# A change to a kernel

A Trainium2 kernel in Tile. Each change is traced through the code before it is run; then its result is given, and at the end why.

## The inputs

From the reference program:

~~~python
D_MODEL = 1024
BATCH = 1
SEQ = 256
DEPTH = 1
M_HEADS = 4
M_HEAD_DIM = 128
M_WIDTH = M_HEADS * M_HEAD_DIM
M_CHUNK = 128
CONV_WIDTH = 4
N_HEADS = 8
N_KV_GROUPS = 2
N_REP = N_HEADS // N_KV_GROUPS
N_HEAD_DIM = 64
N_WIDTH = N_HEADS * N_HEAD_DIM
N_KV_WIDTH = N_KV_GROUPS * N_HEAD_DIM
CMP_BLOCK = 32
CMP_STRIDE = 16
CMP_HIDDEN = 2 * N_HEAD_DIM
SEL_BLOCK = 64
SEL_TOPK = 16
WINDOW = 512
NSA_Q_BLOCK = 64
REL_BUCKETS = 32
REL_MAX_DIST = 1024
N_BRANCH = 2
BRANCH_WIDTH = 512
D_FF = -(-8 * D_MODEL // (3 * 256)) * 256
RMS_EPS = 1e-6
BIG = 1e9
IN_SIZES = (M_WIDTH, M_WIDTH, M_WIDTH, M_WIDTH, M_HEADS, M_HEADS,
            N_WIDTH, 6 * N_KV_WIDTH, 3 * N_HEADS, N_BRANCH * D_MODEL)
D_IN_TOTAL = sum(IN_SIZES)
MEM_LEN = 256
EPS = 1e-6
GLA_HEADS = 4
GLA_DK = D_MODEL // 8
GLA_DV = D_MODEL // 4
GLA_GATE_RANK = 16
GLA_GATE_TEMP = 16.0
GLA_CHUNK = 64
DSA_HEADS = 8
DSA_KV_HEADS = 2
DSA_HEAD_DIM = 128
IDX_HEADS = 8
IDX_DIM = 64
IDX_TOPK_MAX = 256
Q_BLOCK = 128
def setup_inputs(seed=0):
    out = dict(first_inputs(seed))
    for name, value in second_inputs(seed + 1).items():
        if name != "x":
            out[name + "_2"] = value
    return out
def setup_inputs(seed=0):
    import zlib
    import numpy as np
    out = dict(_drawn_inputs(seed))
    spreads = {}
    factors = {'g_mlstm_head': 5.229,
     'g_mem_2': 8.0,
     'b_gla_a2_2': 3.368,
     'gla_norm_2': 45.553,
     'dsa_q_norm_2': 38.992,
     'dsa_k_norm_2': 35.07,
     'idx_k_norm_2': 19.335,
     'mem_q_norm_2': 8.0,
     'mem_k_norm_2': 8.0,
     'b_r1_2': 64.0,
     'b_r2_2': 48.096,
     'g_ffn_2': 8.0}
    for name, (base, spread) in spreads.items():
        noise = np.random.default_rng([zlib.crc32(name.encode()), seed]).standard_normal(out[name].shape)
        drawn = base * np.exp(spread * noise) if base else spread * noise
        out[name] = jnp.asarray(drawn.astype(out[name].dtype))
    for name, factor in factors.items():
        out[name] = (out[name] * factor).astype(out[name].dtype)
    return out
~~~

## The kernel

This version passes the check below. Parts that the changes do not touch are left out, as marked.

~~~python
import math
from contextlib import ExitStack
import concourse.bass as bass
import concourse.tile as tile
from concourse import mybir
from concourse._compat import with_exitstack
F32 = mybir.dt.float32
F16 = mybir.dt.float16
I32 = mybir.dt.int32
AF = mybir.ActivationFunctionType
OP = mybir.AluOpType
AX = mybir.AxisListType
PSUM = bass.MemoryType.PSUM
DRAM = bass.MemoryType.DRAM
T = 256
D = 1024
# ... lines 17 to 19 left out
SW = 512.0
SX = 16.0
# ... lines 22 to 26 left out
DX = 1.0 / (SW * SX)
# ... lines 28 to 31 left out
for _name, _k in (('g_mix', 8), ('g_ffn', 8), ('g_final', 8), ('g_mix2', 8), ('g_mem', 8), ('g_ffn2', 8),
                  ('b_nq', 4), ('b_kv', 4), ('b_qk', 8), ('b_mo', 4), ('b_merge', 16), ('conv', 32),
# ... lines 34 to 38 left out
ROWS = {'vsw': (0, 256), 'sm': (256, 32), 'fg': (288, 4), 'r': (292, 20)}
# ... lines 40 to 42 left out
        self.cm, self.bufs = pool, bufs
# ... lines 44 to 48 left out
    def tile(self, shape, dt, name, tag=None, bufs=None):
        kw = {}
        if tag is not None:
            kw["tag"] = tag
        if bufs or tag in self.bufs:
            kw["bufs"] = bufs or self.bufs[tag]
        return self.pool.tile(shape, dt, name=name, **kw)
OUT_SHAPE = (T, D)
@with_exitstack
def trunk_kernel(ctx, tc, ap, off, dump=None):
    nc = tc.nc
    V, S, PE, G = nc.vector, nc.scalar, nc.tensor, nc.gpsimd
    if dump is None:
        dump = lambda name, t: None
    const = ctx.enter_context(tc.tile_pool(name="const", bufs=1))
    wraw = ctx.enter_context(tc.tile_pool(name="wraw", bufs=3))
    wsp = ctx.enter_context(tc.tile_pool(name="wsp", bufs=3))
    act = ctx.enter_context(tc.tile_pool(name="act", bufs=1))
    gpool = ctx.enter_context(tc.tile_pool(name="gpool", bufs=2))
    wk = ctx.enter_context(TagPool(tc.tile_pool(name="wk", bufs=2), {"w1k": 7, "w2k": 4, "wh": 6}))
    sm = ctx.enter_context(tc.tile_pool(name="sm", bufs=2))
    pmm = ctx.enter_context(tc.tile_pool(name="pmm", bufs=2, space=PSUM))
# ... lines 71 to 73 left out
    def mm_ps():
        return pmm.tile([128, 512], F32, name="mm_ps")
    def at_ps():
        return pat.tile([128, 512], F32, name="at_ps")
    def sm_ps():
        return psm.tile([128, 512], F32, name="sm_ps")
    cols = const.tile([128, NCOL], F32, name="cols")
    nc.sync.dma_start(out=cols, in_=ap['cols'])
    memT = act.tile([128, 8, T], F32, name="memT", tag="R2")
    xT = act.tile([128, 8, T], F32, name="xT", tag="R1")
    rows = const.tile([128, NROW], F32, name="rows")
    def col(name, i=0, n=1):
        o = COLS[name][0] + i
        return cols[:, o:o + n]
    def row(name):
        o, n = ROWS[name]
        return rows[:, o:o + n]
    ident = const.tile([128, 128], F32, name="ident")
    ones = const.tile([128, 128], F32, name="ones")
    V.memset(ones, 1.0)
    G.affine_select(out=ident, in_=ones, pattern=[[1, 128]], compare_op=OP.is_equal, fill=0.0, base=0,
                    channel_multiplier=-1)
    cneg = const.tile([128, 128], F32, name="cneg")
    V.memset(cneg, 0.0)
    G.affine_select(out=cneg, in_=cneg, pattern=[[-1, 128]], compare_op=OP.is_ge, fill=NEG, base=0,
                    channel_multiplier=1)
    cpos = const.tile([128, 128], F32, name="cpos")
    V.memset(cpos, 0.0)
    G.affine_select(out=cpos, in_=cpos, pattern=[[1, 128]], compare_op=OP.is_ge, fill=-NEG, base=0,
                    channel_multiplier=-1)
    cbd = const.tile([128, 128], F32, name="cbd")
    G.affine_select(out=cbd, in_=ones, pattern=[[1, 128]], compare_op=OP.is_ge, fill=0.0, base=0,
                    channel_multiplier=-1)
    V.memset(cbd[0:64, 64:128], 0.0)
    rst = const.tile([128, T], F32, name="rst")
# ... lines 109 to 111 left out
    ident16 = const.tile([128, 128], F16, name="ident16")
    V.tensor_copy(ident16, ident)
    ones16 = const.tile([128, 128], F16, name="ones16")
    V.memset(ones16, 1.0)
    triu = const.tile([128, 128], F16, name="triu")
    G.affine_select(out=triu, in_=ones16, pattern=[[1, 128]], compare_op=OP.is_gt, fill=0.0, base=0,
                    channel_multiplier=-1)
    iota1 = const.tile([128, CAP], F32, name="iota1")
    G.iota(iota1, pattern=[[1, CAP]], base=1, channel_multiplier=0, allow_small_or_imprecise_dtypes=True)
    desc4 = const.tile([128, 2, 4], F32, name="desc4")
    G.iota(desc4, pattern=[[0, 2], [-1, 4]], base=4, channel_multiplier=0, allow_small_or_imprecise_dtypes=True)
    bd4 = const.tile([128, 4], F32, name="bd4")
# ... lines 124 to 127 left out
    def load_raw(name, c, slot=None, parts=1):
        o, nb = off[name]
        b0 = 16 * c
        n = min(16, nb - b0)
        if slot is None:
            raw = wraw.tile([128, 2048], F32, name="raw")
        else:
            raw = act.tile([128, 2048], F32, name="raw_" + slot, tag=slot)
        m = n * 128 // parts
        for i in range(parts):
            src = bass.AP(tensor=ws.tensor, offset=ws.offset + (o + b0) * 16384 + i * m,
                          ap=[[n * 128, 128], [1, m]])
            nc.sync.dma_start(out=raw[:, i * m:i * m + m], in_=src)
        return raw, n
    def wchunk(name, c, slot=None, rslot=None, parts=1, after=()):
        raw, n = load_raw(name, c, rslot, parts)
        if slot is None:
            hl = wsp.tile([128, 2, 2048], F16, name="whl")
        else:
            hl = act.tile([128, 2, 2048], F16, name="whl_" + slot, tag=slot)
        hi, lo = hl[:, 0], hl[:, 1]
        m = n * 128 // parts
        with ExitStack() as st:
          for i in after:
            st.enter_context(tc.issue_after(i.ins))
          for i in range(parts):
            p = slice(i * m, i * m + m)
            S.activation(out=hi[:, p], in_=raw[:, p], func=AF.Copy, scale=SW)
            V.scalar_tensor_tensor(lo[:, p], raw[:, p], SW, hi[:, p], op0=OP.mult, op1=OP.subtract)
        return hi, lo, n
    class Blocks:
        def __init__(self, name, c=0):
            self.name, self.c, self.cur, self.i = name, c, None, 0
        def next(self):
            if self.cur is None or self.i == self.cur[2]:
                self.cur = wchunk(self.name, self.c)
                self.c += 1
                self.i = 0
            s = slice(self.i * 128, self.i * 128 + 128)
            self.i += 1
            return self.cur[0][:, s], self.cur[1][:, s]
    def mtile(out, blk, x, k0, nk, first=True, last=True):
        xh, xl = x
        for k in range(nk):
            wh, wl = blk.next()
            PE.matmul(out, wh, xh[:, k0 + k], start=first and k == 0, stop=False)
            PE.matmul(out, wh, xl[:, k0 + k], start=False, stop=False)
            PE.matmul(out, wl, xh[:, k0 + k], start=False, stop=last and k == nk - 1)
    def mtiles(out, blk, xs, nk):
        for i in range(0, nk, 8):
            mtile(out, blk, xs[i // 8], 0, min(8, nk - i), first=i == 0, last=i + 8 >= nk)
    def projB(name, c, x, w=None):
        hi, lo, n = w or wchunk(name, c)
        w = n * 128 // 8
        hv = hi[:, :n * 128].rearrange("p (k c) -> p k c", k=8)
        lv = lo[:, :n * 128].rearrange("p (k c) -> p k c", k=8)
        xh, xl = x
        ps = mm_ps().rearrange("p (a c) -> p a c", a=2)
        for a in range(2):
            ts = slice(a * 128, a * 128 + 128)
            for k in range(8):
                PE.matmul(ps[:, a, :w], xh[:, k, ts], hv[:, k], start=k == 0, stop=False)
                PE.matmul(ps[:, a, :w], xh[:, k, ts], lv[:, k], start=False, stop=False)
                PE.matmul(ps[:, a, :w], xl[:, k, ts], hv[:, k], start=False, stop=k == 7)
        return ps[:, :, :w]
    def small_proj(wh, wl, c0, n, x):
        xh, xl = x
        ps = sm_ps()[:, :2 * n].rearrange("p (a c) -> p a c", a=2)
        for a in range(2):
            ts = slice(a * 128, a * 128 + 128)
            for k in range(8):
                h, l = wh[:, k, c0:c0 + n], wl[:, k, c0:c0 + n]
                PE.matmul(ps[:, a], xh[:, k, ts], h, start=k == 0, stop=False)
                PE.matmul(ps[:, a], xh[:, k, ts], l, start=False, stop=False)
                PE.matmul(ps[:, a], xl[:, k, ts], h, start=False, stop=k == 7)
        return ps
    def rsqrt(x, n):
        y = sm.tile([128, 16], F32, name="rs_y")[:, :n]
        t = sm.tile([128, 16], F32, name="rs_t")[:, :n]
# ... lines 207 to 212 left out
    def bcast(ps, c, n=128):
        PE.transpose(ps, c.to_broadcast([n, 128]), ident[:n, :n])
    def colsum(ps, parts):
        for i, p in enumerate(parts):
            PE.matmul(ps, p, ones[:p.shape[0], 0:1], start=i == 0, stop=i == len(parts) - 1)
    def split(src, hi, lo, scale, eng=V):
        S.activation(out=hi, in_=src, func=AF.Copy, scale=scale)
# ... lines 220 to 240 left out
    class Sumsq:
        def __init__(self, eng, tag="kvc"):
            self.eng, self.acc, self.ps, self.tag = eng, None, at_ps()[:, :2], tag
        def add(self, src, m, g=None):
            if self.acc is None:
                sq = self.acc = act.tile([128, 2, T], F32, name="sqa", tag=self.tag)
            else:
                sq = wk.tile([128, 2, T], F32, name="sq", tag="w2k")
            if g is None:
                S.activation(out=sq, in_=src[:, m:m + 2], func=AF.Square)
            else:
                for k in range(2):
                    S.activation(out=sq[:, k], in_=src[:, m + k], func=AF.Square, scale=g[:, m + k:m + k + 1])
            acc = self.acc
            if 0 < m < 6:
                self.eng.tensor_tensor(out=acc, in0=acc, in1=sq, op=OP.add)
            if m == 4:
                self.eng.tensor_tensor(out=acc[:, 0], in0=acc[:, 0], in1=acc[:, 1], op=OP.add)
            if m == 6:
                V.tensor_tensor(sq[:, 0], sq[:, 0], sq[:, 1], op=OP.add)
                V.tensor_tensor(sq[:, 0], sq[:, 0], acc[:, 0], op=OP.add)
                for a in range(2):
                    colsum(self.ps[:, a:a + 1], [sq[:, 0, a * 128:a * 128 + 128]])
        def done(self):
            return self.ps
        def all(self, src):
            for m in range(0, 8, 2):
                self.add(src, m)
            return self.done()
    def mean_rsqrt(ps, n, inv):
        x = sm.tile([128, 16], F32, name="ms")[:, :n]
        V.tensor_scalar(x, ps, inv, EPS, op0=OP.mult, op1=OP.add)
        return rsqrt(x, n)
    def log_sigmoid(z, out, p, n):
        a = wk.tile([128, T], F32, name="ls_a", tag="w1k")[:p, :n]
        S.activation(out=a, in_=z, func=AF.Abs)
        S.activation(out=a, in_=a, func=AF.Exp, scale=-1.0)
        S.activation(out=a, in_=a, func=AF.Ln, bias=1.0)
        V.scalar_tensor_tensor(out, z, 0.0, a, op0=OP.min, op1=OP.subtract)
    gs = const.tile([128, 6, 8], F32, name="gs")
    V.tensor_scalar(gs.rearrange("p g k -> p (g k)"), cols[:, 0:48], SX, None, op0=OP.mult)
    G_MIX, G_FFN, G_FIN, G_MIX2, G_MEM, G_FFN2 = (gs[:, i] for i in range(6))
    V.tensor_tensor(G_MIX2, G_MIX2, col('g_final', 0, 8), op=OP.mult)
    w_first = wchunk('memv', 0, parts=2)
    for i in range(2):
        nc.sync.dma_start(out=memT[:, 4 * i:4 * i + 4], in_=ap['memT'][:, 4 * i:4 * i + 4])
    mh = pair("mh", 8, tag="MH")
    for k in range(8):
        S.activation(out=mh[0][:, k], in_=memT[:, k], func=AF.Copy, scale=G_MEM[:, k:k + 1])
# ... lines 290 to 308 stand in the diff
    split(smw[:, :, :56], smh, sml, SW)
    wrg = const.tile([128, 8, 20], F32, name="wrg")
    for k in range(8):
        V.tensor_scalar(wrg[:, k], smw[:, k, 56:], col('g_ffn2', k), None, op0=OP.mult)
    oh = wk.tile([128, 512], F32, name="oh", tag="w2k")
    tab = sm.tile([128, 8], F32, name="tab", bufs=1)
    V.memset(oh, 0.0)
    V.memset(tab, 0.0)
    nc.sync.dma_start(out=oh[:33, :384], in_=ap['onehot'])
    nc.sync.dma_start(out=tab[:32], in_=ap['rel'])
    V.memset(tab[32:33], NEG)
    pe_ = at_ps()
    PE.matmul(pe_[:8, :384], tab, oh[:, :384], start=True, stop=True)
    e8 = wk.tile([8, 384], F32, name="e8", tag="w2k")
    S.activation(out=e8, in_=pe_[:8, :384], func=AF.Copy, scale=8.0)
    edr = dram.tile([8, 384], F32, name="edr")
    G.dma_start(out=edr, in_=e8)
    bt = act.tile([128, 8, T], F32, name="bt", tag="Q8")
# ... lines 327 to 367 stand in the diff
        k2 = wk.tile([128, 3, 272], F32, name="k2", tag="prt")
        V.memset(k2, 0.0)
        nc.sync.dma_start(out=k2[:, 2, 0:32:2], in_=ap['pe'][j])
        G.dma_start(out=k2[0:64, 0, :T], in_=kvc[0:64, j])
# ... lines 372 to 377 stand in the diff
                      start=k == 0, stop=k == 15)
        z = sm.tile([128, 45], F32, name="cz").rearrange("p (g c) -> p g c", g=3)
        V.tensor_copy(z[:, 2, 0:1], ps[:, 2, 0:1])
        V.tensor_scalar(z[:, 0:2], ps[:, 0:2], z[:, 2, 0:1], None, op0=OP.add)
        th = sm.tile([128, 2, 15], F32, name="cth")
        S.activation(out=th, in_=z[:, 0:2], func=AF.Tanh, scale=0.5)
        if j == 0:
            hd = sm.tile([128, 2, 15], F32, name="chd")
            V.scalar_tensor_tensor(hd, th, 1.0, z[:, 0:2], op0=OP.add, op1=OP.mult)
# ... lines 387 to 393 stand in the diff
            for r_ in range(4):
                V.scalar_tensor_tensor(hr[:, :, r_, :15], th, 1.0, z[:, 0:2], op0=OP.add, op1=OP.mult)
            ps = sm_ps()
            for g in range(2):
                PE.matmul(ps[:, 64 * g:64 * g + 64], hr[:, g].rearrange("p r c -> p (r c)"), wc2[:, 1],
                          start=True, stop=True)
            vc0 = sm.tile([128, 128], F32, name="vc0")
            S.activation(out=vc0, in_=ps[:, :128], func=AF.Copy, scale=0.5)
# ... lines 402 to 420 stand in the diff
        V.tensor_tensor(z, z, mx[:, :, None].to_broadcast([128, 8, nb]), op=OP.subtract)
        S.activation(out=z, in_=z, func=AF.Exp, scale=0.125)
        sx = sm.tile([128, 8], F32, name="csx")
        V.tensor_reduce(out=sx, in_=z, axis=AX.X, op=OP.add)
        V.tensor_scalar(sx, sx, 1e-30, None, op0=OP.max)
        V.reciprocal(out=sx, in_=sx)
        V.tensor_tensor(sx, sx, ngt[:, a, 0:24:3], op=OP.mult)
        pc = wk.tile([128, 8, 32], F32, name="cpc", tag="w1k")
        V.memset(pc, 0.0)
        V.tensor_tensor(pc[:, :, :nb], z, sx[:, :, None].to_broadcast([128, 8, nb]), op=OP.mult)
        pt = sm_ps()
        for g in range(2):
            PE.transpose(pt[:, g * 128:g * 128 + 128], pc[:, 4 * g:4 * g + 4].rearrange("p h c -> p (h c)"), ident)
        V.tensor_copy(pct[:, :, a * 128:a * 128 + 128], pt[:, :T].rearrange("p (g i) -> p g i", g=2))
    y12 = pair("y12", 8, tag="Y")
    yn = (y12[0][:, 0:4], y12[1][:, 0:4])
    for r_ in range(4):
        po = pat.tile([128, 512], F32, name="at_ps")
        for g in range(2):
            h = 4 * g + r_
            gp = slice(64 * g, 64 * g + 64)
            zz = []
            for a in range(2):
                n = 128 * (a + 1)
                ps = at_ps()[:, :2 * n].rearrange("p (b j) -> p b j", b=2)
                PE.matmul(ps, nq[gp, r_, a * 128:a * 128 + 128], ksw[gp, :, :n], start=True, stop=True)
                z = wk.tile([128, 2, T], F32, name="az", tag="w2k")
                nm = sm.tile([128, 2], F32, name="anm")
                sx = sm.tile([128, 2], F32, name="asx")
                for b in range(2):
                    V.tensor_tensor_reduce(out=z[:, b, :n], in0=ps[:, b], in1=bt[:, h, n - 1::-1], scale=-0.125,
                                           scalar=3e38, op0=OP.add, op1=OP.min, accum_out=nm[:, b:b + 1])
                    S.activation(out=z[:, b, :n], in_=z[:, b, :n], func=AF.Exp, scale=-1.0, bias=nm[:, b:b + 1],
                                 accum_out=sx[:, b:b + 1])
                V.reciprocal(out=sx, in_=sx)
                V.tensor_tensor(sx, sx, ngt[:, a, 3 * h + 1:3 * h + 3], op=OP.mult)
                for b in range(2):
                    V.tensor_scalar(z[:, b, :n], z[:, b, :n], sx[:, b:b + 1], None, op0=OP.mult)
                zz.append(z)
# ... lines 460 to 466 left out
            PE.matmul(po[gp, :T], vcb[:, g, r_], pct[:, g], start=True, stop=False)
            for b in range(2):
                vv = vsw[:, :, b * 128 + 64 * g:b * 128 + 64 * g + 64]
                PE.matmul(po[gp, :T], vv[:, 0], prt[:, b, 0:2].rearrange("p c j -> p (c j)"), start=False, stop=False)
                PE.matmul(po[gp, 128:T], vv[:, 1], prt[:, b, 2], start=False, stop=b == 1)
        split(po[:, :T], yn[0][:, r_], yn[1][:, r_], SX)
    dump('yn', yn[0])
    xp = act.tile([128, 8, T + 3], F32, name="xp", tag="K8")
    V.memset(xp[:, :, 0:3], 0.0)
    blk = Blocks('qk')
    for m in range(0, 8, 2):
        ps = mm_ps()
        for j in range(2):
            mtile(ps[:, j * T:j * T + T], blk, u, 0, 8)
        for j in range(2):
            S.activation(out=xp[:, m + j, 3:], in_=ps[:, j * T:j * T + T], func=AF.Identity, scale=DX,
                         bias=col('b_qk', m + j))
# ... lines 484 to 486 left out
    G.dma_start(out=mvrow, in_=bass.AP(tensor=r_ap.tensor, offset=r_ap.offset, ap=[[0, 128], [1, 512]]))
    for c in range(2):
        ps = projB('mv', c, u)
        for a in range(2):
            V.scalar_tensor_tensor(mv[:, a, c * T:c * T + T], ps[:, a], DX, mvrow[:, c * T:c * T + T],
# ... lines 492 to 494 left out
    blk = Blocks('mo')
    bo2 = const.tile([128, 4], F32, name="bo2")
    V.tensor_scalar(bo2, col('b_mo', 0, 4), 0.5, None, op0=OP.mult)
    for m in range(0, 4, 2):
        ps = mm_ps()
        for j in range(2):
            mtile(ps[:, j * T:j * T + T], blk, u, 0, 8)
        for j in range(2):
            S.activation(out=tho[:, m + j], in_=ps[:, j * T:j * T + T], func=AF.Tanh, scale=0.5 * DX,
                         bias=bo2[:, m + j:m + j + 1])
    kap = 0.25 * 128 ** -0.5
    cw = const.tile([128, 4, 8], F32, name="cw")
    V.tensor_copy(cw, col('conv', 0, 32).rearrange("p (j m) -> p j m", j=4))
    V.tensor_scalar(cw[:, :, 4:8], cw[:, :, 4:8], kap, None, op0=OP.mult)
    qk = xp[:, :, 3:]
    for m in range(8):
# ... lines 511 to 515 left out
        S.activation(out=th, in_=cv, func=AF.Tanh, scale=0.5 if m < 4 else 0.5 / kap)
        V.scalar_tensor_tensor(qk[:, m], th, 1.0, cv, op0=OP.add, op1=OP.mult)
    dump('qk', qk)
    gr = act.tile([4, 6, T], F32, name="gr", tag="R2")
    ps = sm_ps()
    for q in range(2):
        for a in range(2):
            PE.transpose(ps[:4, q * T + a * 128:q * T + a * 128 + 128], smx[:, a, 4 * q:4 * q + 4], ident)
# ... lines 524 to 528 left out
    for a in range(2):
        s = slice(a * 128, a * 128 + 128)
        V.tensor_tensor_scan(out=bc[:, s], data0=one4, data1=lf[:, s], initial=0.0, op0=OP.mult, op1=OP.add)
    V.tensor_tensor(gg_, gr[:, 0], bc, op=OP.subtract)
    m1 = sm.tile([4, 2], F32, name="m1")
    V.tensor_tensor_scan(out=mp[:, :128], data0=one4, data1=gg_[:, :128], initial=0.0, op0=OP.mult, op1=OP.max)
    V.tensor_tensor(m1[:, 0:1], bc[:, 127:128], mp[:, 127:128], op=OP.add)
    V.tensor_tensor_scan(out=mp[:, 128:], data0=one4, data1=gg_[:, 128:], initial=m1[:, 0:1], op0=OP.mult, op1=OP.max)
    V.tensor_tensor(em, bc, mp, op=OP.add)
    S.activation(out=em, in_=em, func=AF.Exp, scale=-1.0)
# ... lines 539 to 541 left out
    S.activation(out=wl, in_=gg_[:, :128], func=AF.Exp, bias=m1[:, 1:2])
    S.activation(out=si, in_=mp[:, 128:], func=AF.Exp, scale=-1.0, bias=m1[:, 0:1])
    ps = sm_ps()
# ... lines 545 to 549 left out
    dump('gc', gc)
    pcl = at_ps()
    for h in range(4):
        qh, kh = qk[:, h], qk[:, 4 + h]
        pb = at_ps()
# ... lines 555 to 559 left out
        pk = at_ps()
        PE.transpose(pk[:, :128], kh[:, :128], ident)
        kt = wk.tile([128, 128], F32, name="kt", tag="wh")
        S.copy(out=kt, in_=pk[:, :128])
# ... lines 564 to 568 left out
        S.copy(out=cst[:, :129], in_=pk[:, 128:257])
        ptl = wk.tile([128, 2, 128], F32, name="ptl", tag="w1k")
        pn = at_ps()
        for a in range(2):
            s = slice(a * 128, a * 128 + 128)
# ... lines 574 to 576 left out
            S.activation(out=dm, in_=dm, func=AF.Exp, scale=-1.0, bias=gc[:, a, h:h + 1])
            V.tensor_tensor(ptl[:, a], dm, pn[:, 256 + a * 128:384 + a * 128], op=OP.mult)
        for a in range(2):
            s = slice(a * 128, a * 128 + 128)
# ... lines 581 to 587 left out
        S.copy(out=num[:, h], in_=pn[:, :T])
        nsq = wk.tile([128, T], F32, name="nsq", tag="w1k")
        S.activation(out=nsq, in_=pn[:, :T], func=AF.Square)
        for a in range(2):
            colsum(pcl[:, 8 + 4 * a + h:8 + 4 * a + h + 1], [nsq[:, a * 128:a * 128 + 128]])
    dd = sm.tile([128, 8], F32, name="dd")
    ms = sm.tile([128, 8], F32, name="msd")
    S.activation(out=dd, in_=pcl[:, :8], func=AF.Abs)
    V.tensor_tensor(dd, dd, gc[:, 4:6].rearrange("p a h -> p (a h)"), op=OP.max)
    V.tensor_scalar(dd, dd, 1e18, None, op0=OP.min)
    V.tensor_tensor(dd, dd, dd, op=OP.mult)
    V.tensor_scalar(ms, pcl[:, 8:16], 1.0 / 128, None, op0=OP.mult)
    V.scalar_tensor_tensor(ms, dd, EPS, ms, op0=OP.mult, op1=OP.add)
    rr = rsqrt(ms, 8)
    ym = (y12[0][:, 4:8], y12[1][:, 4:8])
    for h in range(4):
# ... lines 604 to 606 left out
        V.scalar_tensor_tensor(num[:, h], num[:, h], col('g_head', h), pb[:, :T], op0=OP.mult, op1=OP.mult)
        V.scalar_tensor_tensor(num[:, h], tho[:, h], 1.0, num[:, h], op0=OP.add, op1=OP.mult)
        split(num[:, h], ym[0][:, h], ym[1][:, h], 0.5 * SX)
    dump('ym', ym[0])
    def gate_tiles(nm, bias, gi, x):
        gt = gpool.tile([128, 8, T], F32, name="thg")
        blk = Blocks(nm, 4 * gi)
        for m in range(0, 8, 2):
            ps = mm_ps()
            for j in range(2):
                mtile(ps[:, j * T:j * T + T], blk, x, 0, 8)
            for j in range(2):
                i = 8 * gi + m + j
                S.activation(out=gt[:, m + j], in_=ps[:, j * T:j * T + T], func=AF.Tanh, scale=0.5 * DX,
                             bias=bias[:, i:i + 1])
        return gt
    bm2 = const.tile([128, 16], F32, name="bm2")
    V.tensor_scalar(bm2, col('b_merge', 0, 16), 0.5, None, op0=OP.mult)
    class Gated:
# ... lines 626 to 628 left out
        def add(self, gt, nm, y, nk, out=None, scale=None):
            blk = Blocks(nm)
            for m in range(0, 8, 2):
                ps = mm_ps()
                for j in range(2):
                    mtile(ps[:, j * T:j * T + T], blk, y, 0, nk)
# ... lines 635 to 646 left out
    def residual(nm, xs, nk, res, dst, desc, after):
        blk = Blocks(nm)
        for m in range(0, 8, 2):
            ps = mm_ps()
            for j in range(2):
                mtiles(ps[:, j * T:j * T + T], blk, xs, nk)
            V.scalar_tensor_tensor(dst[:, m:m + 2].rearrange("p k t -> p (k t)"), ps, desc,
# ... lines 654 to 660 left out
    ss = Sumsq(G)
    residual('wout', [mix], 8, xT, x1, DX, lambda m: ss.add(x1, m))
    dump('x1', x1)
    f = pair("f", 8, tag="U")
    normed(x1, G_FFN, mean_rsqrt(ss.done(), 2, 1.0 / D), f)
    mk = act.tile([128, 8, T], F32, name="mk", tag="K8")
    mkp = const.tile([128, 8], F32, name="mkp")
    blk_mk = Blocks('memk')
    def memk_half(i):
        pc = sm_ps()
        for m in range(4 * i, 4 * i + 4, 2):
            ps = mm_ps()
            for j in range(2):
                mtile(ps[:, j * T:j * T + T], blk_mk, mh, 0, 8)
            S.activation(out=mk[:, m:m + 2].rearrange("p k t -> p (k t)"), in_=ps, func=AF.Copy, scale=DX)
            sq = wk.tile([128, 2, T], F32, name="sq", tag="w2k")
            S.activation(out=sq.rearrange("p k t -> p (k t)"), in_=ps, func=AF.Square, scale=DX)
# ... lines 678 to 685 left out
    def gu_unit(blk, x, hid, i, scale, extra=None):
        ps = mm_ps()
# ... lines 688 to 690 left out
        S.activation(out=th, in_=ps[:, :T], func=AF.Tanh, scale=0.5 * DX)
# ... lines 692 to 700 left out
    blk = Blocks('gu')
# ... lines 702 to 727 left out
    V.tensor_tensor(rm2, rmem, rmem, op=OP.mult)
# ... lines 729 to 744 left out
    def sq_cols(ps, src_ps, heads, nh, K=128):
        sq = wk.tile([128, 2, T], F32, name="sq", tag="w2k")
        S.activation(out=sq[:K].rearrange("p k t -> p (k t)"), in_=src_ps[:K], func=AF.Square, scale=DX)
# ... lines 748 to 754 left out
    blk = Blocks('iq')
    for m in range(0, 4, 2):
        ps = mm_ps()
        for j in range(2):
            mtile(ps[:, j * T:j * T + T], blk, u2, 0, 8)
        S.activation(out=iq[:, m:m + 2].rearrange("p k t -> p (k t)"), in_=ps, func=AF.Copy, scale=DX)
    ik = act.tile([128, T], F32, name="ik")
    blk = Blocks('ik')
    ps = mm_ps()
    mtile(ps[:, :T], blk, u2, 0, 8)
    S.activation(out=ik, in_=ps[:, :T], func=AF.Copy, scale=DX)
    sq = wk.tile([128, T], F32, name="iks", tag="w1k")
    S.activation(out=sq[:64], in_=ps[:64, :T], func=AF.Square, scale=DX)
# ... lines 768 to 777 left out
    ps = small_proj(smh, sml, 32, 24, u2)
    V.tensor_scalar(sm2, ps, DX, None, op0=OP.mult)
# ... lines 780 to 795 left out
        G.affine_select(out=dg, in_=dg, pattern=[[-1, 128]], compare_op=OP.is_ge, fill=-3e38, base=0,
                        channel_multiplier=1)
# ... lines 798 to 803 left out
        V.tensor_tensor(dg, dg, cneg, op=OP.add)
    blk = Blocks('dk')
    ps = mm_ps()
    for j in range(2):
        mtile(ps[:, j * T:j * T + T], blk, u2, 0, 8)
    S.activation(out=dk.rearrange("p k t -> p (k t)"), in_=ps, func=AF.Copy, scale=DX)
# ... lines 810 to 820 left out
    ps = projB('dv', 0, u2)
    S.activation(out=dv, in_=ps, func=AF.Copy, scale=DX)
    dq = act.tile([128, 8, T], F32, name="dq", tag="Q8")
    blk = Blocks('dq')
    pc = at_ps()
    for m in range(0, 8, 2):
        ps = mm_ps()
        for j in range(2):
            mtile(ps[:, j * T:j * T + T], blk, u2, 0, 8)
        S.activation(out=dq[:, m:m + 2].rearrange("p k t -> p (k t)"), in_=ps, func=AF.Copy, scale=DX)
# ... lines 831 to 869 left out
    blk = Blocks('mq')
    pc = at_ps()
    for m in range(0, 8, 2):
        ps = mm_ps()
        for j in range(2):
            mtile(ps[:, j * T:j * T + T], blk, u2, 0, 8)
        S.activation(out=mq[:, m:m + 2].rearrange("p k t -> p (k t)"), in_=ps, func=AF.Copy, scale=DX)
# ... lines 877 to 912 left out
    ps = sm_ps()
# ... lines 914 to 926 left out
        ps = at_ps()[:, :T]
        PE.matmul(ps, wa2[:, h * 128:h * 128 + 128], alow, start=True, stop=True)
        S.activation(out=ke[:, h], in_=ps, func=AF.Identity, bias=col('b_a2', h))
    S.activation(out=ec, in_=ke, func=AF.Abs)
    S.activation(out=ec, in_=ec, func=AF.Exp, scale=-1.0)
    S.activation(out=ec, in_=ec, func=AF.Ln, bias=1.0)
# ... lines 933 to 936 left out
        V.tensor_tensor_scan(out=cum[:, h], data0=rst, data1=ke[:, h], initial=0.0, op0=OP.mult, op1=OP.add)
    S.activation(out=ec, in_=cum, func=AF.Exp)
    V.tensor_copy(el, ec[:, :, 63::64])
    S.activation(out=cum, in_=cum, func=AF.Exp, scale=-1.0)
    gq, gk = ec, cum
    for nm_, dst, e_, s_ in (('gq', gq, ec, DX * 128 ** -0.5), ('gk', gk, cum, DX)):
        blk = Blocks(nm_)
# ... lines 944 to 954 left out
        ps = projB('gv', c, u2)
        S.activation(out=gv[:, :, c * T:c * T + T], in_=ps, func=AF.Copy, scale=DX)
# ... lines 957 to 967 left out
        ps = at_ps()
# ... lines 969 to 971 left out
        S.copy(out=ket.rearrange("p a d -> p (a d)"), in_=ps[:, :T])
# ... lines 973 to 995 left out
        S.copy(out=og[:, 2 * h:2 * h + 2].rearrange("p k t -> p (k t)"), in_=po)
        ogs = wk.tile([128, 2, T], F32, name="ogs", tag="w2k")
        S.activation(out=ogs.rearrange("p k t -> p (k t)"), in_=po, func=AF.Square)
        G.tensor_tensor(out=ogs[:, 0], in0=ogs[:, 0], in1=ogs[:, 1], op=OP.add)
# ... lines 1000 to 1003 left out
    blk = Blocks('gg')
    for h in range(4):
        ps = mm_ps()
# ... lines 1007 to 1009 left out
        S.activation(out=th, in_=ps, func=AF.Tanh, scale=0.5 * DX)
        V.scalar_tensor_tensor(th, th, 1.0, ps, op0=OP.add, op1=OP.mult)
# ... lines 1012 to 1018 left out
        V.tensor_tensor(oo, oo, th, op=OP.mult)
# ... lines 1020 to 1026 left out
    G.dma_start(out=grow, in_=bass.AP(tensor=g_ap.tensor, offset=g_ap.offset, ap=[[0, 128], [1, D]]))
    x3 = act.tile([128, 8, T], F32, name="x3", tag="K8")
    x3t = act.tile([128, 2, D], F32, name="x3t", tag="R1")
    zt = act.tile([128, 2, D], F32, name="zt", tag="Q8")
    sq3 = act.tile([128, 2, 4], F32, name="sq3")
    lgp = [at_ps() for _ in range(2)]
    def x3_after(m):
# ... lines 1034 to 1040 left out
        cs = slice(m * 128, m * 128 + 256)
# ... lines 1042 to 1044 left out
        S.copy(out=x3t[:, :, cs], in_=pt)
        V.tensor_tensor(zt[:, :, cs], pt, grow[:, None, cs].to_broadcast([128, 2, 256]), op=OP.mult)
    residual('wout2', [mg], 8, x2, x3, DO, x3_after)
    dump('x3', x3)
    r3 = const.tile([128, 4], F32, name="r3")
    ms3 = sm.tile([128, 2, 1], F32, name="ms3", bufs=1)
    V.tensor_reduce(out=ms3, in_=sq3, axis=AX.X, op=OP.add)
    V.tensor_copy(r3[:, 0:2], mean_rsqrt(ms3.rearrange("p a o -> p (a o)"), 2, 1.0 / D))
    V.tensor_scalar(r3[:, 2:4], r3[:, 0:2], SX, None, op0=OP.mult)
    lg = act.tile([128, 2, 20], F32, name="lg")
    for a in range(2):
        V.scalar_tensor_tensor(lg[:, a], lgp[a][:, :20], r3[:, a:a + 1], row('r'), op0=OP.mult, op1=OP.add)
    dump('lg', lg)
    xt = act.tile([128, 2, 2, D], F16, name="xt", tag="U")
    for a in range(2):
        S.activation(out=xt[:, 0, a], in_=zt[:, a], func=AF.Copy, scale=r3[:, 2 + a:3 + a])
    def bc4(c):
        return c.to_broadcast([128, 2, 4])
    def smt(name, n=4, dt=F32):
        return sm.tile([128, 2, n], dt, name=name, bufs=1)
    def first_max(v, tag, dt=F32):
        mx = smt(tag + "m", 1)
        V.tensor_reduce(out=mx, in_=v, axis=AX.X, op=OP.max)
        eq = smt(tag + "e")
        V.tensor_tensor(eq, v, bc4(mx), op=OP.is_equal)
        V.tensor_tensor(eq, eq, desc4, op=OP.mult)
        p = smt(tag + "p", 1)
        V.tensor_reduce(out=p, in_=eq, axis=AX.X, op=OP.max)
        one = smt(tag + "o", 4, dt)
        V.tensor_tensor(one, eq, bc4(p), op=OP.is_equal)
# ... lines 1075 to 1083 left out
    pos = sm.tile([128, 2, 4], F32, name="pos", bufs=1)
    V.scalar_tensor_tensor(pos.rearrange("p a g -> p (a g)"), pr_[:, 0:8], 1.0, gsel.rearrange("p a g -> p (a g)"),
                           op0=OP.add, op1=OP.mult)
    cnt = sm.tile([128, 1], I32, name="cnt", bufs=1)
    V.tensor_reduce(out=cnt, in_=pr_[:, 8:12], axis=AX.X, op=OP.max)
    def one_hots(off):
        g_ = act.tile([128, 2, 4, CAP], F16, name="slot1h")
        for a in range(2):
            p_ = pos[:, a]
            if off:
                p_ = sm.tile([128, 4], F32, name="poff")
# ... lines 1095 to 1102 left out
    V.tensor_tensor(gd, gl, bc4(gmx), op=OP.subtract)
    S.activation(out=gd, in_=gd, func=AF.Exp)
    gw = smt("gw", 1)
    V.tensor_reduce(out=gw, in_=gd, axis=AX.X, op=OP.add)
    V.reciprocal(out=gw, in_=gw)
    es4 = sm.tile([128, 2, 4, 4], F32, name="es4", bufs=1)
# ... lines 1109 to 1119 left out
    V.tensor_tensor(ed, m2_, m1_, op=OP.subtract)
    S.activation(out=ed, in_=ed, func=AF.Exp)
    w0 = smt("w0", 1)
    V.tensor_scalar(w0, ed, 1.0, None, op0=OP.add)
    V.reciprocal(out=w0, in_=w0)
    V.tensor_tensor(w0, w0, gw, op=OP.mult)
    w1_ = smt("w1", 1)
    V.tensor_tensor(w1_, w0, ed, op=OP.mult)
    c4 = smt("c4")
    V.tensor_tensor(c4, o1, bc4(w0), op=OP.mult)
    c4b = smt("c4b")
    V.tensor_tensor(c4b, o2, bc4(w1_), op=OP.mult)
    V.tensor_tensor(c4, c4, c4b, op=OP.add)
    cmb = sm.tile([128, 2, 4, 4], F32, name="cmb", bufs=1)
# ... lines 1134 to 1136 left out
    dump('cmb', cmb)
    ch = sm.tile([128, 2, 16], F16, name="ch", bufs=1)
    cl = sm.tile([128, 2, 16], F16, name="cl", bufs=1)
    cmb_ = cmb.rearrange("p a g e -> p a (g e)")
    first = [S.activation(out=ch, in_=cmb_, func=AF.Copy, scale=SC)]
    first.append(V.scalar_tensor_tensor(cl, cmb_, SC, ch, op0=OP.mult, op1=OP.subtract))
    RAW0 = ('G23', 'G23', 'G23', 'G23')
    RAWS = (None, None, None, 'G23', 'R2', 'Y')
    SLOTS = ('N8', 'MH', 'Y2', 'MV', None, None, None, 'Q8')
    nchunk = [0]
    def xchunk(name, c):
# ... lines 1148 to 1150 left out
        return wchunk(name, c, SLOTS[n % len(SLOTS)], rslot, after=first if n in (6, 7) else ())
    def moe_round(g1h):
# ... lines 1153 to 1155 left out
        def gather(g):
            for s_ in range(2):
                for dh in range(2):
                    ps = at_ps()[:, :4 * CAP]
# ... lines 1160 to 1167 left out
        def weights(g):
            ps = at_ps()
# ... lines 1170 to 1174 left out
            S.activation(out=cb[:, 4 * g:4 * g + 4].rearrange("p e s -> p (e s)"), in_=ps[:, :4 * CAP], func=AF.Copy,
                         scale=0.5 * DX * DX * SH / SC)
# ... lines 1177 to 1179 left out
        def unit(e):
            g = e // 4
            ps = mm_ps()[:, :4 * CAP].rearrange("p (m s) -> p m s", m=4)
            for half, nm in enumerate(('eg', 'eu')):
                hi, lo, _ = xchunk(nm, e)
                for m in range(2):
                    o = ps[:, 2 * half + m]
                    for k in range(8):
                        b = slice((8 * m + k) * 128, (8 * m + k) * 128 + 128)
                        s_ = slice(g * CAP, g * CAP + CAP)
# ... lines 1190 to 1193 left out
        def glu(e, ps):
            th = wk.tile([128, 2, CAP], F32, name="eth", tag="w1k")
            S.activation(out=th, in_=ps[:, 0:2], func=AF.Tanh, scale=0.5 * DX)
            V.scalar_tensor_tensor(th, th, 1.0, ps[:, 0:2], op0=OP.add, op1=OP.mult)
            V.tensor_tensor(th, th, ps[:, 2:4], op=OP.mult)
            G.tensor_tensor(out=th, in0=th, in1=cb[:, e:e + 1].to_broadcast([128, 2, CAP]), op=OP.mult)
            hh = wk.tile([128, 2, 2, CAP], F16, name="ehid", tag="w1k")
            split(th, hh[:, 0], hh[:, 1], 1.0, G)
            hid[e] = hh
        def down(e):
# ... lines 1204 to 1207 left out
            for c in range(2):
                for k in range(2):
                    for i, (x_, w_) in enumerate(((0, hi), (0, lo), (1, hi))):
                        PE.matmul(dps[c], hh[:, x_, k], w_[:, k * D + c * 512:k * D + c * 512 + 512],
# ... lines 1212 to 1223 left out
        ps = unit(0)
        weights(0)
        glu(0, ps)
        for e in range(1, 16):
# ... lines 1228 to 1232 left out
            if e == 3:
                pt = pat.tile([128, 1024], F16, name="at_ps")
# ... lines 1235 to 1238 left out
                out_ps[:] = [[at_ps() for _ in range(2)] for _ in range(2)]
# ... lines 1240 to 1250 left out
def _pack(inp):
    import numpy as np
    g = {k: np.asarray(v) for k, v in inp.items()}
# ... lines 1254 to 1258 left out
    def chunked(b):
        out = []
        for i in range(0, len(b), 16):
            out.append(b[i:i + 16].transpose(1, 0, 2).reshape(-1))
        return np.concatenate(out), len(b)
    def A(w):
        return chunked(blocksA(w))
    def inter(a, b):
# ... lines 1267 to 1269 left out
        return np.stack([A_, B_], axis=1).reshape(-1, 128, 128)
    def Bc(w):
        n = w.shape[1]
        a = w.reshape(8, 128, n // 256, 256).transpose(2, 1, 0, 3)
        return a.reshape(-1), 8 * n // 128
    nqw = w_in[:, 2056:2568].reshape(D, 2, 4, 64).transpose(0, 2, 1, 3).reshape(D, 512)
    kv = w_in[:, 2568:3336].reshape(D, 6, 128)
    b_in = g['b_in'][0]
    bkv = b_in[2568:3336].reshape(6, 128)
    wb = g['w_branch'][0]
    wb1 = wb[1].reshape(2, 4, 64, D).transpose(1, 0, 2, 3).reshape(512, D)
    o2 = {}
    s = 0
    for n_, k_ in (('gq', 512), ('gk', 512), ('gv', 1024), ('gg', 1024), ('ga', 16), ('dq', 1024), ('dk', 256),
                   ('dv', 256), ('iq', 512), ('ik', 64), ('iw', 8), ('mq', 1024), ('gates', 3072)):
        o2[n_] = w2[:, s:s + k_]
        s += k_
# ... lines 1287 to 1293 stand in the diff
        ('gu', chunked(inter(g['w_gate'][0], g['w_up'][0]))), ('down', A(g['w_down'][0])),
        ('memk', A(mkv[:, :D])), ('memv', Bc(mkv[:, D:])), ('iq', A(o2['iq'])),
        ('ik', A(np.concatenate([o2['ik'], o2['ik']], axis=1))), ('dk', A(o2['dk'])), ('dv', Bc(o2['dv'])),
        ('dq', A(o2['dq'])), ('gq', A(o2['gq'])), ('gk', A(o2['gk'])), ('gv', Bc(o2['gv'])), ('gg', A(o2['gg'])),
        ('mq', A(o2['mq'])), ('gates', A(o2['gates'])), ('wod', A(g['w_o_dsa_2'][0])), ('wog', A(g['w_o_gla_2'][0])),
        ('wom', A(g['w_o_mem_2'][0])), ('wout2', A(g['w_out_2'][0])),
        ('eg', chunked(np.concatenate([blocksA(eg[e]) for e in range(16)]))),
        ('eu', chunked(np.concatenate([blocksA(eu[e]) for e in range(16)]))),
        ('ed', (edn.reshape(16, 2, 128, D).transpose(0, 2, 1, 3).reshape(-1), 256)),
    ]
    off, n = {}, 0
    for name, (arr, nb) in items:
        off[name] = (n, nb)
        n += nb
    arrays = {'w': np.concatenate([a for _, (a, _) in items])}
    def colsof(v):
        return v.reshape(-1, 128).T
    gh = lambda v: np.concatenate([v, v])
    parts = {
# ... lines 1313 to 1319 stand in the diff
        'dsa_q': colsof(g['dsa_q_norm_2'][0]), 'dsa_k': colsof(g['dsa_k_norm_2'][0]),
        'mem_q': colsof(g['mem_q_norm_2'][0]), 'mem_k': colsof(g['mem_k_norm_2'][0]),
        'gla_g': colsof(g['gla_norm_2'][0]), 'b_a2': colsof(g['b_gla_a2_2'][0]), 'b_gate': colsof(g['b_gate_2'][0]),
    }
    arrays['cols'] = np.concatenate([parts[k] for k in COLS], axis=1)
    arrays['rows'] = np.concatenate([bkv[3], bkv[5], b_in[2048:2056], b_in[3336:3360],
                                     g['b_fgate'][0], g['b_r1_2'][0], g['b_r2_2'][0]])
    wsm = np.concatenate([w_in[:, 2048:2056], w_in[:, 3336:3360], o2['iw'], o2['ga'], g['w_r1_2'][0],
                          g['w_r2_2'][0]], axis=1)
    arrays['wsm'] = wsm.reshape(8, 128, 76).transpose(1, 0, 2)
    arrays['xT'] = g['x'][0].reshape(T, 8, 128).transpose(2, 1, 0)
    arrays['memT'] = g['mem_2'][0].reshape(T, 8, 128).transpose(2, 1, 0)
    arrays['wc1'] = g['w_cmp1'][0].reshape(2, 16, 128, 128).transpose(0, 2, 1, 3).reshape(2, 128, 2048)
# ... lines 1333 to 1338 left out
    dist = np.arange(384) - 127
    n_ = np.maximum(dist, 0)
    nf = np.maximum(n_, 1).astype(np.float32)
    large = 16 + (np.log(nf / np.float32(16)) / np.float32(math.log(64.0)) * np.float32(16)).astype(np.int32)
    bucket = np.where(n_ < 16, n_, np.minimum(large, 31))
    bucket = np.where(dist < 0, 32, bucket)
    oh = np.zeros((33, 384), np.float32)
    oh[bucket, np.arange(384)] = 1.0
    arrays['onehot'] = oh
    return {k: np.ascontiguousarray(v) for k, v in arrays.items()}, off
def kernel(**inputs):
    import numpy as np
# ... lines 1351 to 1363 left out
    return y.reshape(1, T, D)
~~~

## The check

Each version is built for the chip and then run in the instruction-level simulator with its race detector on. The run must end, and the outputs must be finite and agree with the reference within bounds. A version can fail by a data race, a semaphore race, a deadlock, NaN or inf, wrong values, a read of memory that it has not written, or a refusal by the build. The simulator fills memory that was never written with NaN and refuses most reads of bytes that still belong to an earlier tile. Tile gives a tile its slot at its first write; tiles of one tag take their slots in the order in which the code first writes them, while other ready work may be reordered; a deadlock over slots is found when the kernel is built. The race detector takes semaphore waits and drains, with what follows from them, as order. Queue order serves between TensorE's matmuls and transposes, except in the row-tile case below; on another engine it does not order a compute instruction's write after an earlier compute instruction's read, whatever the distance. It also counts as data races, when nothing orders them, two engines on one PSUM bank and 32-partition quadrant, reads included; two matmuls from different row tiles of one tiling mode into one bank and quadrant; and two Pool instructions in which different Q7 cores both read or both write the same 16 partitions, the cores being counted from each operand's start partition. A wait on an engine's compute instruction covers its earlier compute instructions. Most reads of SBUF or PSUM bytes last written under another tensor's name are refused, padding included.

## Change 1, to the kernel above

~~~diff
--- before.py
+++ after.py
@@ -290,19 +290,21 @@
         V.scalar_tensor_tensor(mh[1][:, k], memT[:, k], G_MEM[:, k:k + 1], mh[0][:, k], op0=OP.mult, op1=OP.subtract)
     memv = act.tile([128, 2, D], F32, name="memv", tag="MV")
     def memv_chunk(c):
-        ps = projB('memv', c, mh, w_first if c == 0 else None)
+        ps = projB('memv', c, mh, w_first if c == 0 else wchunk('memv', c, parts=2))
         S.activation(out=memv[:, :, c * T:c * T + T], in_=ps, func=AF.Copy, scale=DX)
+    memv_chunk(0)
     for i in range(4):
         nc.sync.dma_start(out=xT[:, 2 * i:2 * i + 2], in_=ap['xT'][:, 2 * i:2 * i + 2])
+    memv_chunk(1)
     r = mean_rsqrt(Sumsq(V, "pct").all(xT), 2, 1.0 / D)
     u = pair("u", 8, tag="U")
     normed(xT, G_MIX, r, u)
     dump('u', u[0])
-    for c in range(4):
-        memv_chunk(c)
+    memv_chunk(2)
+    memv_chunk(3)
     r_ap = ap['rows']
     nc.sync.dma_start(out=rows, in_=bass.AP(tensor=r_ap.tensor, offset=r_ap.offset, ap=[[0, 128], [1, NROW]]))
-    smw = wraw.tile([128, 2048], F32, name="raw")[:, :608].rearrange("p (k c) -> p k c", k=8)
+    smw = act.tile([128, 608], F32, name="smw", tag="Y").rearrange("p (k c) -> p k c", k=8)
     nc.sync.dma_start(out=smw, in_=ap['wsm'])
     smh = const.tile([128, 8, 56], F16, name="smh")
     sml = const.tile([128, 8, 56], F16, name="sml")
@@ -327,41 +329,23 @@
     G.dma_start(out=bt, in_=bass.AP(tensor=edr.tensor, offset=edr.offset, ap=[[1, 128], [384, 8], [1, T]]))
     n8 = act.tile([128, 8, T], F32, name="n8", tag="N8")
     nq, ksw, vsw = n8[:, 0:4], n8[:, 4:6], n8[:, 6:8]
-    blk = Blocks('nq')
-    for m in range(0, 4, 2):
-        ps = mm_ps()
-        for j in range(2):
-            mtile(ps[:, j * T:j * T + T], blk, u, 0, 8)
-        for j in range(2):
-            S.activation(out=nq[:, m + j], in_=ps[:, j * T:j * T + T], func=AF.Identity, scale=DX,
-                         bias=col('b_nq', m + j))
     kvc = act.tile([128, 2, T], F32, name="kvc")
     blk = Blocks('kv')
-    for m, dst in ((0, ksw), (2, kvc)):
+    for m, dst in ((0, kvc), (2, ksw)):
         ps = mm_ps()
         for j in range(2):
             mtile(ps[:, j * T:j * T + T], blk, u, 0, 8)
         for j in range(2):
             S.activation(out=dst[:, j], in_=ps[:, j * T:j * T + T], func=AF.Identity, scale=DX,
                          bias=col('b_kv', m + j))
-    ps = projB('vsw', 0, u)
-    for a in range(2):
-        V.scalar_tensor_tensor(vsw[:, a], ps[:, a], DX, row('vsw'), op0=OP.mult, op1=OP.add)
-    smx = act.tile([128, 2, 32], F32, name="smx")
-    ps = small_proj(smh, sml, 0, 32, u)
-    for a in range(2):
-        V.scalar_tensor_tensor(smx[:, a], ps[:, a], DX, row('sm'), op0=OP.mult, op1=OP.add)
-        V.tensor_tensor(smx[:, a, 4:8], smx[:, a, 4:8], row('fg'), op=OP.add)
-    dump('smx', smx)
-    ngt = act.tile([128, 2, 24], F32, name="ngt")
-    S.activation(out=ngt, in_=smx[:, :, 8:32], func=AF.Tanh, scale=0.5)
-    V.tensor_scalar(ngt, ngt, 0.5, 0.5, op0=OP.mult, op1=OP.add)
     rmem = const.tile([128, 2], F32, name="rmem")
     V.tensor_copy(rmem, mean_rsqrt(Sumsq(G, "vcb").all(memT), 2, 1.0 / D))
-    kc = act.tile([128, 16], F32, name="kc")
+    kc = act.tile([128, 2, 16], F32, name="kc")
+    V.memset(kc, 0.0)
     vcb = act.tile([128, 2, 4, 64], F32, name="vcb")
     wc2 = const.tile([128, 2, 64], F32, name="wc2")
     nc.sync.dma_start(out=wc2, in_=ap['wcmp2'])
+    cw1, ck2 = [], []
     for j in range(2):
         w1 = gpool.tile([128, 8, T], F32, name="thg").rearrange("p k t -> p (k t)")
         nc.sync.dma_start(out=w1, in_=ap['wc1'][j])
@@ -372,6 +356,10 @@
         G.dma_start(out=k2[0:64, 1, :T], in_=kvc[64:128, j])
         G.dma_start(out=k2[64:128, 0, :T - 1], in_=kvc[0:64, j, 1:])
         G.dma_start(out=k2[64:128, 1, :T - 1], in_=kvc[64:128, j, 1:])
+        cw1.append(w1)
+        ck2.append(k2)
+    def compress(j):
+        w1, k2 = cw1[j], ck2[j]
         ps = sm_ps()[:, :45].rearrange("p (g c) -> p g c", g=3)
         for k in range(16):
             PE.matmul(ps, w1[:, k * 128:k * 128 + 128], k2[:, :, 2 * k:2 * k + 225:16],
@@ -387,7 +375,9 @@
             ps = sm_ps()
             for g in range(2):
                 PE.matmul(ps[64 * g:64 * g + 64, :15], wc2[:, 0], hd[:, g], start=True, stop=True)
-            S.activation(out=kc[:, :15], in_=ps[:, :15], func=AF.Copy, scale=0.5)
+            for g in range(2):
+                gp = slice(64 * g, 64 * g + 64)
+                S.activation(out=kc[gp, g, :15], in_=ps[gp, :15], func=AF.Copy, scale=0.5)
         else:
             hr = wk.tile([128, 2, 4, 32], F32, name="chr", tag="w1k")
             V.memset(hr, 0.0)
@@ -402,19 +392,38 @@
             for g in range(2):
                 for r_ in range(4):
                     V.tensor_scalar(vcb[:, g, r_], vc0[:, 64 * g:64 * g + 64], bd4[:, r_:r_ + 1], None, op0=OP.mult)
-    dump('kc', kc[:, :15])
-    dump('vcb', vcb)
+    blk = Blocks('nq')
+    def nq_pair(m):
+        ps = mm_ps()
+        for j in range(2):
+            mtile(ps[:, j * T:j * T + T], blk, u, 0, 8)
+        for j in range(2):
+            S.activation(out=nq[:, m + j], in_=ps[:, j * T:j * T + T], func=AF.Identity, scale=DX,
+                         bias=col('b_nq', m + j))
+    nq_pair(0)
+    compress(0)
+    nq_pair(2)
+    compress(1)
+    ps = projB('vsw', 0, u)
+    for a in range(2):
+        V.scalar_tensor_tensor(vsw[:, a], ps[:, a], DX, row('vsw'), op0=OP.mult, op1=OP.add)
+    smx = act.tile([128, 2, 32], F32, name="smx")
+    ps = small_proj(smh, sml, 0, 32, u)
+    for a in range(2):
+        V.scalar_tensor_tensor(smx[:, a], ps[:, a], DX, row('sm'), op0=OP.mult, op1=OP.add)
+        V.tensor_tensor(smx[:, a, 4:8], smx[:, a, 4:8], row('fg'), op=OP.add)
+    dump('smx', smx)
+    ngt = act.tile([128, 2, 24], F32, name="ngt")
+    S.activation(out=ngt, in_=smx[:, :, 8:32], func=AF.Tanh, scale=0.5)
+    V.tensor_scalar(ngt, ngt, 0.5, 0.5, op0=OP.mult, op1=OP.add)
     pct = act.tile([128, 2, T], F32, name="pct")
     for a in range(2):
         nb = 7 if a == 0 else 15
         z = wk.tile([128, 8, 15], F32, name="cmz", tag="w1k")[:, :, :nb]
-        for g in range(2):
-            ps = at_ps()[:, :64].rearrange("p (h c) -> p h c", h=4)
-            for r_ in range(4):
-                PE.matmul(ps[:, r_, :nb], nq[64 * g:64 * g + 64, r_, a * 128:a * 128 + 128],
-                          kc[64 * g:64 * g + 64, :nb], start=True, stop=True)
-            V.tensor_tensor(z[:, 4 * g:4 * g + 4], ps[:, :, :nb],
-                            bt[:, 4 * g:4 * g + 4, 16 * (nb - 1)::-16], op=OP.add)
+        ps = at_ps()[:, :128].rearrange("p (g h c) -> p g h c", g=2, h=4)
+        for r_ in range(4):
+            PE.matmul(ps[:, :, r_], nq[:, r_, a * 128:a * 128 + 128], kc, start=True, stop=True)
+        V.tensor_tensor(z, ps.rearrange("p g h c -> p (g h) c")[:, :, :nb], bt[:, :, 16 * (nb - 1)::-16], op=OP.add)
         mx = sm.tile([128, 8], F32, name="cmx")
         V.tensor_reduce(out=mx, in_=z, axis=AX.X, op=OP.max)
         V.tensor_scalar(mx, mx, -1e20, None, op0=OP.max)
@@ -1287,7 +1296,7 @@
     mkv = g['w_mem_kv_2'][0]
     eg, eu, edn = g['w_gate_2'][0], g['w_up_2'][0], g['w_down_2'][0]
     items = [
-        ('nq', A(nqw)), ('kv', A(np.concatenate([kv[:, 2], kv[:, 4], kv[:, 0], kv[:, 1]], axis=1))),
+        ('nq', A(nqw)), ('kv', A(np.concatenate([kv[:, 0], kv[:, 1], kv[:, 2], kv[:, 4]], axis=1))),
         ('vsw', Bc(np.concatenate([kv[:, 3], kv[:, 5]], axis=1))),
         ('qk', A(w_in[:, :1024])), ('mv', Bc(w_in[:, 1024:1536])), ('mo', A(w_in[:, 1536:2048])),
         ('merge', A(w_in[:, 3360:])), ('wb1', A(wb1)), ('wb0', A(wb[0])), ('wout', A(g['w_out'][0])),
@@ -1313,7 +1322,7 @@
         'g_mix': colsof(g['g_norm_mix'][0]), 'g_ffn': colsof(g['g_norm_ffn'][0]), 'g_final': colsof(g['g_final']),
         'g_mix2': colsof(g['g_mix_2'][0]), 'g_mem': colsof(g['g_mem_2'][0]), 'g_ffn2': colsof(g['g_ffn_2'][0]),
         'b_nq': colsof(b_in[2056:2568].reshape(2, 4, 64).transpose(1, 0, 2).reshape(-1)),
-        'b_kv': colsof(np.concatenate([bkv[2], bkv[4], bkv[0], bkv[1]])),
+        'b_kv': colsof(np.concatenate([bkv[0], bkv[1], bkv[2], bkv[4]])),
         'b_qk': colsof(b_in[:1024]), 'b_mo': colsof(b_in[1536:2048]), 'b_merge': colsof(b_in[3360:]),
         'conv': np.concatenate([colsof(g['conv_qk'][0][j]) for j in range(4)], axis=1),
         'g_head': colsof(g['g_mlstm_head'][0]), 'idx_k': colsof(gh(g['idx_k_norm_2'][0])),
~~~

### Trace

1. The hunks in order.
 - memv: chunks 0 and 1 move before and after the xT loads, and chunks 1–3 use `wchunk('memv', c, parts=2)`. This touches `wraw`, `wsp`, `mm_ps` and MV.
 - `smw` moves from the `raw` tag of `wraw` to `act` tag "Y", shape [128, 608].
 - The nq projection leaves the front. The kv projection writes kvc from m=0 and ksw from m=2. vsw, smx and ngt move down.
 - `kc` grows from [128,16] to [128,2,16] and gets a memset.
 - The w1/k2 loads are split from the compute, which becomes `compress(j)`; both thg slots and both prt tiles are held.
 - The kc evacuation becomes two activations, one for each 64-partition half.
 - `nq_pair` and `compress` are interleaved; two dumps go.
 - Compressed scores use one K=128 matmul per r_ into one 128-column PSUM view.
 - Host: the columns of 'kv' and 'b_kv' are reordered.

2. memv. For c=0, `w_first` is consumed, as before. For c=1..3, n=16: 'memv' is `Bc` of 1024 columns, which gives 8·1024/128 = 64 blocks. With parts=2, m = 16·128//2 = 1024. Part 0 covers columns 0..1023 and part 1 covers 1024..2047, each from offset `+ i*m` with row pitch 2048. Both halves of raw, hi and lo are written before `projB` reads them. Does chunk 1 need anything not yet written? It reads `mh`, filled by the loop over k above it. MV receives columns 0:256, 256:512, 512:768 and 768:1024, so all of it is written.

3. Slots for memv. `w_first` holds one of three slots in `wraw` and `wsp`, and its reader is now the first projection. Chunks 1, 2 and 3 follow in code order, each read by its own projB. Each `mm_ps` of the two is freed by its own activation. No cycle forms. xT is written by the four loads before `Sumsq(V, "pct").all(xT)`.

4. `smw` under tag "Y". Who writes its bytes? `nc.sync.dma_start(out=smw, in_=ap['wsm'])`, where wsm is reshaped to 8×76 = 608 values per partition, so the whole tile is written under this name. Its readers are `split(smw[:, :, :56], smh, sml, SW)` and the wrg loop over `smw[:, k, 56:]`. The next printed tile of the tag is `y12`, created after the compressed branch and first written by the split of `po`; RAWS uses 'Y' much later still. Could y12 be asked for while smw has a reader left? The last smw reader is the wrg loop, far earlier, and it depends on nothing from y12. The slot passes on once. The tag takes the size of its largest member: 608·4 = 2432 bytes is below a 2048-float raw tile, so nothing grows. `pair` is left out, but its role for y12 is unchanged.

5. kv order. Host: blocks 0,1 = kv[0], kv[1]; blocks 2,3 = kv[2], kv[4]. Device: `((0, kvc), (2, ksw))`. `Blocks('kv')` runs sequentially, 8 blocks for each m tile: m=0,1 use chunk 0, m=2,3 use chunk 1. Bias: `col('b_kv', m + j)` gives bkv[0], bkv[1] for kvc and bkv[2], bkv[4] for ksw. Weights and biases agree with the old meaning: the removed host order had 2,4 in front for ksw and 0,1 behind for kvc.

6. w1/k2 loading. Trip j=0: w1 takes thg slot 0, k2 takes prt slot 0. Trip j=1: slot 1 of each. `gpool` has bufs=2. `wk` has bufs=2, and "prt" is not among the overrides `{"w1k": 7, "w2k": 4, "wh": 6}`, so it also has 2. Can holding both pairs at once deadlock? The next thg user is `gate_tiles` and the next printed prt use is in the attention loop, both after `compress(1)`. Any earlier prt user would be free by then. k2 is memset in full, then the pe DMA and four kvc DMAs write disjoint regions. kvc is written at m=0, before these DMAs in code order, and Tile carries the semaphores.

7. `compress(j)` scoping. `w1, k2 = cw1[j], ck2[j]` picks the right tiles. ps, z, th, hd, hr and vc0 are assigned before use inside the function. `k2[:, :, 2 * k:2 * k + 225:16]` has 15 entries; at k=15 the last index is 30+224 = 254, below 272. `nq_pair` reads the outer `blk`, which is `Blocks('nq')` at both calls and is rebound only later at 'qk'. `nq_pair(0)` consumes chunk 0 (tiles 0,1); `nq_pair(2)` consumes chunk 1 (tiles 2,3). The kv chunks are finished before that, so the weight slots rotate in written order.

8. vcb. `Sumsq(G, "vcb").all(memT)` first writes a tile of tag vcb and reads it last at m=6 on VectorE; its result is evacuated to `rmem`. `compress(1)` then writes vcb, first write later in code order. The slot handover is from the sum-of-squares accumulator to vcb, and nothing the accumulator needs waits on vcb.

9. kc evacuation. hd matmuls write `ps[64*g:64*g+64, :15]`, each M=64, K=128. Activations read `ps[0:64,:15]` into `kc[0:64,0,:15]` and `ps[64:128,:15]` into `kc[64:128,1,:15]`. Operands start at 0 and 64, on quadrant boundaries. The remaining entries (the other half of each block, and column 15) come from `V.memset(kc, 0.0)`, which covers all 32 columns. Could memset land after the activation? Same tile, VectorE then ScalarE: a write-after-write that Tile tracks.

10. Scores. The stationary `nq[:, r_, a*128:a*128+128]` is [128,128]; partitions 0..63 carry group 0 and 64..127 group 1, per the host transpose of nqw. The moving operand is kc [128,2,16], block diagonal. Output `ps[:, :, r_]` is [128,2,16] at columns 64g+16r_+c. At r_=0: 0..15 and 64..79; r_=1: 16..31 and 80..95; r_=3: 48..63 and 112..127. All 128 columns are written once. The value at g is the group-g product plus 64 terms of finite × 0, equal to the old K=64 sum.

11. Does `start=True` four times in one bank harm earlier columns? The Trainium skill's PSUM page says first_mm clears bits of the bank, not data, and a lone matmul overwrites. Each r_ is a one-matmul group on disjoint columns, so no partial sum is lost. Row tiles: all four use the full 128 rows, so no two row tiles meet in the bank; the old K=64 pair is gone.

12. Addition. `ps.rearrange("p g h c -> p (g h) c")`: strides 64 and 16 with h=4 merge to step 16. The cut `:nb` gives [128,8,7] or [128,8,15]. `bt[:, :, 16*(nb-1)::-16]`: for nb=7, 96,80,...,0, seven entries; for nb=15, 224 down to 0, fifteen. Head h=4g+r_ matches both. There is one PSUM input and one SBUF input, legal for VectorE, both starting at partition 0.

13. Moved reads. vsw, smx and ngt are still written before their first readers: `ngt[:, a, 0:24:3]` in the softmax follows its write, vsw is read only in the attention loop, and smx is written before the ngt activation that reads it. `row('vsw')` and `row('sm')` come from the earlier rows DMA. n8 is now first written through ksw, then nq, then vsw; the regions 4:6, 0:4 and 6:8 are disjoint.

14. Space. kc grows by 64 bytes a partition and the smw move adds none to Y; growth is small.

15. No fault is established. The riskiest new access is the K=128 product with block-diagonal kc, closed by `V.memset(kc, 0.0)` together with the two half-partition activations. Next comes smw in Y, closed by its last read in the wrg loop, before y12. What remains open is the left-out bodies (`pair`, `normed`) and the slot schedule. The forecast is a pass.

Verdict before the run: it passes the check (chance of passing: 87 in 100).

### Result

The version passed the check.

## Why change 1 passed

A near version deadlocked:

~~~text
DeadlockException: Deadlock detected!
Tile sqa_909 (needed by I-910, InstActivation from kernel.py::250) is waiting for a slot of tag 'vcb' of pool 'act' (bufs=1); all of that tag's slots are held by vcb_591.
Tile mm_ps_1681 (needed by I-1687, InstMatmult from kernel.py::173) is waiting for a slot of tag 'mm_ps' (without tag= or offset=, a tile's tag is its name) of pool 'pmm' (bufs=2); all of that tag's slots are held by mm_ps_1571, mm_ps_1627.
Tile whl_2164 (needed by I-2165, InstActivation from kernel.py::155) is waiting for a slot of tag 'whl' (without tag= or offset=, a tile's tag is its name) of pool 'wsp' (bufs=3); all of that tag's slots are held by whl_1684, whl_1740, whl_2108.
[cut]
~~~

From that version to this one:

~~~diff
--- before.py
+++ after.py
@@ -339,4 +339,6 @@
             S.activation(out=dst[:, j], in_=ps[:, j * T:j * T + T], func=AF.Identity, scale=DX,
                          bias=col('b_kv', m + j))
+    rmem = const.tile([128, 2], F32, name="rmem")
+    V.tensor_copy(rmem, mean_rsqrt(Sumsq(G, "vcb").all(memT), 2, 1.0 / D))
     kc = act.tile([128, 2, 16], F32, name="kc")
     V.memset(kc, 0.0)
@@ -415,6 +417,4 @@
     S.activation(out=ngt, in_=smx[:, :, 8:32], func=AF.Tanh, scale=0.5)
     V.tensor_scalar(ngt, ngt, 0.5, 0.5, op0=OP.mult, op1=OP.add)
-    rmem = const.tile([128, 2], F32, name="rmem")
-    V.tensor_copy(rmem, mean_rsqrt(Sumsq(G, "vcb").all(memT), 2, 1.0 / D))
     pct = act.tile([128, 2, T], F32, name="pct")
     for a in range(2):
~~~

The easiest place to break was the one slot of `act` tag "vcb" (bufs=1). Two of its tiles matter here: `sqa`, the accumulator of `Sumsq(G, "vcb").all(memT)`, and `vcb`, written by `compress(1)`. Here the rmem line stands before both compress calls. `sqa` is therefore written first, read last at m=6, and released with nothing of vcb needed; vcb then takes the slot.

The near version differs only in placing the rmem lines after the ngt lines, behind `compress(1)`. There vcb is written first and keeps the slot until its last reader, `PE.matmul(po[gp, :T], vcb[:, g, r_], pct[:, g], ...)`. The message says just that: sqa_909 waits for tag 'vcb', held by vcb_591.

The way back is likely `at_ps`. Sumsq's own `at_ps` tile must be first written before the score and attention tiles of that tag; its `colsum` needs sqa; and the attention matmuls that would free vcb need those later tiles. The waits on mm_ps and whl are likely knock-on. The deciding rule, slots given at first write in code order within a tag, is Tile's as the check states it; the message shows the held slot.

On a chip. No chip run of this version is shown, and a pass in the simulator leaves that open.

The trace in hindsight. The forecast was right. Step 8 decided it: the slot passes "from the sum-of-squares accumulator to vcb", and "nothing the accumulator needs waits on vcb". The near run shows what happens in the opposite order. Recounted: 608·4 = 2432 bytes, k2's last index 254, score columns 64g+16r_+c, 7 and 15 bias entries, kc growth of 64 bytes. Step 15 ranked the K=128 product above the vcb order, though step 8 had closed that order. Step 6's claim about the next prt user rested on an allocation left out, and step 15 left `pair` and `normed` open; the pass settles these doubts for the simulator.

To carry over. When blocks are reordered around a pool tag with bufs=1 that a scratch accumulator and a long-lived tile share, check that the accumulator is still first written before the long-lived tile. Otherwise check that nothing that frees the long-lived tile must wait for the accumulator, including through another tag such as `at_ps`.
